# A change to a kernel

A Trainium2 kernel in raw Bass. Each change is traced through the code before it is run; then its result is given, and at the end why.

## The inputs

From the reference program:

~~~python
D_MODEL = 1024
BATCH = 1
SEQ = 256
DEPTH = 2
HEAD_DIM = 64
BRANCH_WIDTH = D_MODEL // 2
MIX_WIDTH = 2 * BRANCH_WIDTH
IN_WIDTH = 4 * MIX_WIDTH
N_HEADS_A = BRANCH_WIDTH // (2 * HEAD_DIM)
N_HEADS_B = BRANCH_WIDTH // HEAD_DIM
N_HEADS_C = BRANCH_WIDTH // HEAD_DIM
N_HEADS_D = BRANCH_WIDTH // HEAD_DIM
DIL_PAIRS = ((128, 1), (512, 4), (2048, 16))
MOBA_BLOCK = 256
MOBA_TOPK = 3
MOBA_CHUNK = 32
Q_BLOCK = 128
N_EVEN = (DEPTH + 1) // 2
N_ODD = DEPTH // 2
EPS = 1e-6
NEG_INF = -1e30
kernel_name = 'hybrid_diff_dilated_moba_stickbreak'
_drawn_inputs = setup_inputs
def setup_inputs(seed: int = 0) -> dict:
    key = jax.random.key(seed)
    ks = jax.random.split(key, 15)
    f32 = jnp.float32
    def nrm(k, shape, sd):
        return jax.random.normal(k, shape, f32) * sd
    return {
        'x': nrm(ks[0], (BATCH, SEQ, D_MODEL), 1.0),
        'c': nrm(ks[1], (BATCH, D_MODEL), 1.0),
        'norm_w': 1.0 + nrm(ks[2], (DEPTH, D_MODEL), 0.02),
        'w_mod': nrm(ks[3], (DEPTH, D_MODEL, 3 * D_MODEL), 0.5 * D_MODEL ** -0.5),
        'b_mod': nrm(ks[4], (DEPTH, 3 * D_MODEL), 0.02),
        'w_in': nrm(ks[5], (DEPTH, D_MODEL, IN_WIDTH), D_MODEL ** -0.5),
        'w_out': nrm(ks[6], (DEPTH, MIX_WIDTH, D_MODEL), MIX_WIDTH ** -0.5),
        'a_q_norm': 1.0 + nrm(ks[7], (N_EVEN, HEAD_DIM), 0.02),
        'a_k_norm': 1.0 + nrm(ks[8], (N_EVEN, HEAD_DIM), 0.02),
        'a_lambda': nrm(ks[9], (N_EVEN, 4, HEAD_DIM), 0.1),
        'a_subln': 1.0 + nrm(ks[10], (N_EVEN, 2 * HEAD_DIM), 0.02),
        'b_q_norm': 1.0 + nrm(ks[11], (N_EVEN, HEAD_DIM), 0.02),
        'b_k_norm': 1.0 + nrm(ks[12], (N_EVEN, HEAD_DIM), 0.02),
        'c_q_norm': 1.0 + nrm(ks[13], (N_ODD, HEAD_DIM), 0.02),
        'c_k_norm': 1.0 + nrm(ks[14], (N_ODD, HEAD_DIM), 0.02),
    }
def setup_inputs(seed=0):
    import zlib
    import numpy as np
    out = dict(_drawn_inputs(seed))
    spreads = {}
    factors = {'norm_w': 8.0,
     'b_mod': 3.503,
     'a_q_norm': 8.0,
     'a_k_norm': 8.0,
     'a_lambda': 8.0,
     'a_subln': 8.0,
     'b_q_norm': 8.0,
     'b_k_norm': 8.0,
     'c_q_norm': 8.0,
     'c_k_norm': 8.0}
    for name, (base, spread) in spreads.items():
        noise = np.random.default_rng([zlib.crc32(name.encode()), seed]).standard_normal(out[name].shape)
        drawn = base * np.exp(spread * noise) if base else spread * noise
        out[name] = __import__('jax').numpy.asarray(drawn.astype(out[name].dtype))
    for name, factor in factors.items():
        out[name] = (out[name] * factor).astype(out[name].dtype)
    return out
~~~

## The kernel

This version passes the check below. Parts that the changes do not touch are left out, as marked.

~~~python
import math
from contextlib import ExitStack
import concourse.bass as bass
from concourse import mybir
F32 = mybir.dt.float32
F32R = mybir.dt.float32r
BF16 = mybir.dt.bfloat16
ALU = mybir.AluOpType
ACT = mybir.ActivationFunctionType
AX = mybir.AxisListType
P = 128
D = 1024
S = 256
LAYERS = 2
KB = D // P
HD = 64
EPS = 1e-6
SCALE = HD ** -0.5
MASKED = 1e30
LAMBDA_INIT = 0.8 - 0.6 * math.exp(-0.3 * 0)
CHUNK = 512
UNIT = 256
KH = KB // 2
RAW = 6
PIECES = 3
AHEAD = 2
MAPW = 384
IN_UNITS = 16
UNITS = 20
SLOTS = 2 * UNITS
CHUNKS = UNITS // 2
ORDER = (1, 0, 2, 5, 4, 6, 3, 7)
K1, Q1, V1, K2, Q2, V2, G1, G2 = range(8)
FIRST_MAP = (11, 23)
FIRST_D = 21
TURN_LAG, PV_LAG = 2, 3
TRI_LAG, PV_LAG_D = 2, 3
GATE_AT = (26, 28, 30, 32)
SUBLN_AT = (24, 26)
MOD_CHUNKS = 8
MOD_AT = {(0, (3 + g if g < 20 else 13 + g)): divmod(g, 4) for g in range(24)}
MOD_AT.update({(1, 4 + 2 * g): divmod(24 + g, 4) for g in range(8)})
MOD_SUM_LAG = 2
MOD_SUM_AT = {(layer, h + MOD_SUM_LAG): i for (layer, h), (i, step) in MOD_AT.items() if step == 3}
MOD_PE = (3, 7)
R_C, R_NORM, R_BMOD = 0, KB, KB + LAYERS * KB
R_QK = R_BMOD + LAYERS * 3 * KB
R_SUBLN = R_QK + 6
ROWS = R_SUBLN + 1
C_ID, C_MEAN, C_HEAD, C_MEAN128, C_TRI, C_NEG = (P * i for i in range(6))
C_DIST, C_CAUSAL, C_DIL = (P * 6 + S * i for i in range(3))
C_LATE = 2 * P
CONSTS = P * 6 + S * 3
V_A, V_B, V_GATE = 0, 2 * KB, 4 * KB
V_QK = 6 * KB
V_SUBLN = V_QK + 6
V_CACT = V_SUBLN + 1
V_TMP = V_CACT + KB
V_LAM = V_TMP + 8
V_EPS = V_LAM + 8
V_N = V_EPS + 2
def work(h):
    if 0 <= h - 2 * IN_UNITS < 4:
        return IN_UNITS + h % 2, (h - 2 * IN_UNITS) // 2
    return h // 2, h % 2
def lo_first(layer, h):
    return h >= 2 * IN_UNITS or layer == 1 and h == 2 * IN_UNITS - 1
def stored_at(h):
    return [h - 36] if 36 <= h < 39 else []
def done(n):
    return SLOTS * (n // UNITS) + next(h for h in range(SLOTS) if work(h) == (n % UNITS, 1)) + 1
def maps_at(layer, h, lag=0):
    out = []
    for m in range(16 if layer == 0 else 8):
        if h == FIRST_MAP[m // 8] + m % 8 + lag - (m == 15 and lag == PV_LAG):
            out.append(m)
    return out
def sticks_at(layer, h, lag=0):
    h -= lag
    return [h - FIRST_D] if layer == 1 and 0 <= h - FIRST_D < 8 else []
def head_of(layer, m):
    if layer == 0 and m < 8:
        return m // 2 if m % 2 else None
    return m - 4 if layer == 0 else 12 + m
def normed(layer, u):
    return u < IN_UNITS and u // 2 in ((K1, Q1, K2, Q2) if layer == 0 else (K1, Q1))
def norms():
    out = []
    for layer in range(LAYERS):
        out.append((layer, -1, "rms", 0))
        for h in range(SLOTS):
            if h % 2 and h >= 3 and normed(layer, (h - 3) // 2):
                out.append((layer, h, "unit", (h - 3) // 2))
            if layer == 0 and h in SUBLN_AT:
                out.append((layer, h, "subln", SUBLN_AT.index(h)))
    return out
NORMS = norms()
def norm_at(layer, h):
    return [(j, kind, i) for j, (la, hh, kind, i) in enumerate(NORMS) if (la, hh) == (layer, h)]
def freed_by_vector(n):
    u = n % UNITS
    return u // 2 in (G1, G2) or u >= IN_UNITS
def frees(n, vector):
    return sum(freed_by_vector(i) == vector for i in range(n + 1))
SQUARED = [sum(kind != "rms" for _, _, kind, _ in NORMS[:j + 1]) for j in range(len(NORMS))]
UNIT_NORMS = [j for j, (_, _, kind, _) in enumerate(NORMS) if kind == "unit"]
def turned_by(layer, m):
    return m // 2 + 1 if layer == 0 and m < 8 else (m - 3 if layer == 0 else 13 + m)
def slope(layer, m):
    if layer == 0 and m < 8:
        return 2.0 ** (-8.0 * (m // 2 + 1) / 4)
    return 2.0 ** (-(m % 8 + 1))
def program(nc, x, w_mod, w_in, w_out, a_lambda, vectors, consts, out):
    with ExitStack() as ctx:
        def sb(name, shape, dt=F32):
            return ctx.enter_context(nc.sbuf_tensor(name, shape, dt))
        def bank(name):
            return ctx.enter_context(nc.psum_tensor(name, [P, 512], F32))
        def sem(name):
            return ctx.enter_context(nc.semaphore(name))
        raw = sb("raw", [P, RAW, KH, CHUNK])
        w_hi = sb("w_hi", [P, PIECES, KH, UNIT], F32R)
        w_lo = sb("w_lo", [P, PIECES, KH, UNIT], F32R)
        h_hi = sb("h_hi", [P, KB, S], F32R)
        h_lo = sb("h_lo", [P, KB, S], F32R)
        y_hi = sb("y_hi", [P, KB, S], F32R)
        y_lo = sb("y_lo", [P, KB, S], F32R)
        xT = sb("xT", [P, KB, S])
        y = sb("y", [P, KB, S])
        gates = sb("gates", [P, KB, S])
        kT = sb("kT", [P, 2, 4, S])
        qZ = sb("qZ", [P, 2, 8, S])
        val = sb("val", [P, 2, 2, CHUNK])
        n_raw = sb("n_raw", [P, 2, 512])
        n_sq = sb("n_sq", [P, 512])
        part_hi = sb("part_hi", [P, 2 * MAPW], F32R)
        part_lo = sb("part_lo", [P, 2 * MAPW], F32R)
        exact = sb("exact", [P, 4, P], F32R)
        n_y0 = sb("n_y0", [P, 512])
        n_t = sb("n_t", [P, 512])
        logits = sb("logits", [P, 2, 512])
        probs = sb("probs", [P, 3, 512])
        probsT = sb("probsT", [P, 2, 512])
        bias = sb("bias", [P, 2, S])
        lam = logits[:, 0, 0:4 * HD].rearrange("p (i d) -> p i d", i=4)
        acc_v = sb("acc_v", [P, CHUNK])
        acc_g = sb("acc_g", [P, 2, CHUNK])
        x_sum = acc_g[:, 0, 0:S]
        rows = sb("rows", [P, P])
        cols = sb("cols", [P, ROWS])
        v = sb("v", [P, V_N])
        cst = sb("cst", [P, CONSTS])
        mask_id = sb("mask_id", [P, P], BF16)
        mask_tri = sb("mask_tri", [P, P], BF16)
        stat = sb("stat", [P, 2, 8])
        dist, causal, dilated = (cst[:, o:o + S] for o in (C_DIST, C_CAUSAL, C_DIL))
        ident, mean, tri = (cst[:, o:o + P] for o in (C_ID, C_MEAN, C_TRI))
        head_mean_r, mean128_r, tri_r, neg_r = (exact[:, i, :] for i in range(4))
        sq_hi, sq_lo = part_hi[:, 0:512], part_lo[:, 0:512]
        sp_hi, sp_lo = ([t[:, i * MAPW:(i + 1) * MAPW] for i in range(2)] for t in (part_hi, part_lo))
        x_tok = y[:, :, :].rearrange("p a b -> p (a b)").rearrange("p (t f) -> p t f", t=2)
        out_tok = x_tok
        proj = [bank("proj0"), bank("proj1")]
        sumsq = bank("sumsq")
        score = [bank("score0"), bank("score1"), bank("turned")]
        turned = score[2]
        mixed = bank("mixed")
        final = score + [mixed]
        small = bank("small")
        def bank_of(n):
            u = n % UNITS
            return sumsq if u == IN_UNITS + 1 else proj[u % 2 if u < IN_UNITS + 2 else u - IN_UNITS - 2]
        raw_full = [sem(f"raw_full{i}") for i in range(RAW)]
        x_in, vec_in, lam_in = sem("x_in"), sem("vec_in"), sem("lam_in")
        cst_in, late_in = sem("cst_in"), sem("late_in")
        masks_ok = sem("masks_ok")
        zeroed = sem("zeroed")
        cols_T, cols_ok = sem("cols_T"), sem("cols_ok")
        act_c = sem("act_c")
        vec_c = sem("vec_c")
        xT_T, xT_ok = sem("xT_T"), sem("xT_ok")
        mod_v = sem("mod_v")
        mod_pe = sem("mod_pe")
        mod_part = sem("mod_part")
        mod_T, mod_ok = sem("mod_T"), sem("mod_ok")
        hi_done, lo_done = sem("hi_done"), sem("lo_done")
        xsq, x_rms, x_normed = sem("xsq"), sem("x_rms"), sem("x_normed")
        h_pre, h_hi_ok, h_ok = sem("h_pre"), sem("h_hi_ok"), sem("h_ok")
        half_done = sem("half_done")
        free_act, free_dve = sem("free_act"), sem("free_dve")
        exact_ok = sem("exact_ok")
        sq_full, sq_hi_ok = sem("sq_full"), sem("sq_hi_ok")
        sq_ok, ssq_ok = sem("sq_ok"), sem("ssq_ok")
        xsum = sem("xsum")
        sp_full_hi, sp_ok = sem("sp_full_hi"), sem("sp_ok")
        ln_ok, y0_ok, y0_sq = (sem(n) for n in ("ln_ok", "y0_ok", "y0_sq"))
        nt_ok, norm_ok = sem("nt_ok"), sem("norm_ok")
        g_step, ln_sigmoid = sem("g_step"), sem("ln_sigmoid")
        slope_ok, bias_ok = sem("slope_ok"), sem("bias_ok")
        score_ok, logit_ok, exp_ok, prob_ok = (sem(n) for n in ("score_ok", "logit_ok", "exp_ok", "prob_ok"))
# ... lines 201 to 208 left out
        needed = {("w", i): 4 * i - AHEAD for i in range(1, CHUNKS * LAYERS)}
        needed.update({("mod_g", i): SLOTS * layer + h for (layer, h), (i, step) in MOD_AT.items() if step == 0})
        chunks += sorted(needed, key=lambda key: (needed[key], key[0] != "w"))
        halves = [(kind, i, half) for kind, i in chunks for half in range(2)]
        place = {key: n for n, key in enumerate(halves)}
        def source(kind, i, half):
            if kind == "mod_v":
                w, col = w_mod[0], CHUNK * i
            elif kind == "mod_g":
                w, col = (w_mod[0], CHUNK * (4 + i)) if i < 2 else (w_mod[1], CHUNK * (i - 2))
            elif i % CHUNKS < IN_UNITS // 2:
                w, col = w_in[i // CHUNKS], CHUNK * ORDER[i % CHUNKS]
            else:
                w, col = w_out[i // CHUNKS], CHUNK * (i % CHUNKS - IN_UNITS // 2)
            return w[half * KH * P:(half + 1) * KH * P, col:col + CHUNK].rearrange("(k p) n -> p k n", p=P)
        def raw_block(kind, i, k):
            return raw[:, place[kind, i, k // KH] % RAW, k % KH, :]
        def raw_piece(piece):
            u, half = work(piece % SLOTS)
            chunk = CHUNKS * (piece // SLOTS) + u // 2
            return raw[:, place["w", chunk, half] % RAW, :, (u % 2) * UNIT:(u % 2 + 1) * UNIT]
        def wait_raw(eng, kind, i, half):
            n = place[kind, i, half]
            eng.wait_ge(raw_full[n % RAW], 16 * (n // RAW + 1))
# ... lines 233 to 263 left out
        def _(act):
# ... lines 265 to 269 left out
            for i in range(4):
                act.wait_ge(xT_T, i + 1)
                nc.scalar.activation(xT[:, 2 * i:2 * i + 2, :], proj[i % 2][:, :], ACT.Copy).then_inc(xT_ok, 1)
            def split_hi(piece):
                wait_raw(act, "w", piece // 4, work(piece % SLOTS)[1])
                if piece >= PIECES:
                    act.wait_ge(half_done, piece - PIECES + 1)
                nc.scalar.activation(w_hi[:, piece % PIECES, :, :], raw_piece(piece), ACT.Copy).then_inc(hi_done, 1)
            def norm_seed(j, width):
                act.wait_ge(ssq_ok, j + 1)
                if j:
                    act.wait_ge(norm_ok, j)
                nc.scalar.activation(n_y0[:, 0:width], sumsq[:, 0:width], ACT.Ln,
                                     bias=v[:, V_EPS:V_EPS + 1]).then_inc(ln_ok, 1)
                act.wait_ge(ln_ok, j + 1)
                nc.scalar.activation(n_y0[:, 0:width], n_y0[:, 0:width], ACT.Exp, scale=-0.5).then_inc(y0_ok, 1)
                act.wait_ge(y0_ok, j + 1)
                nc.scalar.activation(n_t[:, 0:width], n_y0[:, 0:width], ACT.Square).then_inc(y0_sq, 1)
            def take_unit(layer, u):
                n = UNITS * layer + u
                group, part = u // 2, u % 2
                b = proj[n % 2]
                act.wait_ge(half_done, done(n))
                if normed(layer, u):
# ... lines 294 to 310 left out
                else:
                    i = 2 * (group - G1) + part
                    act.wait_ge(h_ok, KB * (layer + 1))
                    nc.scalar.activation(gates[:, 2 * i:2 * i + 2, :],
                                         b[:, :].rearrange("p (a s) -> p a s", a=2), ACT.Abs).then_inc(g_step, 1)
                    g, steps = gates[:, 2 * i:2 * i + 2, :], 4 * (4 * layer + i)
                    act.wait_ge(g_step, steps + 1)
                    nc.scalar.activation(g, g, ACT.Exp, scale=-1.0).then_inc(g_step, 1)
                    act.wait_ge(g_step, steps + 2)
                    nc.scalar.activation(g, g, ACT.Ln, bias=1.0).then_inc(g_step, 1)
            def take_gates(layer, i):
                g = gates[:, 2 * i:2 * i + 2, :]
                act.wait_ge(ln_sigmoid, 4 * layer + i + 1)
                nc.scalar.activation(g, g, ACT.Exp).then_inc(g_step, 1)
            def square_x(layer, i):
                if layer:
                    act.wait_ge(free_dve, frees(UNITS * layer - 4 + i, True))
                    act.wait_ge(y_ok, 4 * layer)
                else:
                    act.wait_ge(xT_ok, i + 1)
                nc.scalar.activation(gates[:, 2 * i:2 * i + 2, :], xT[:, 2 * i:2 * i + 2, :], ACT.Square).then_inc(xsq, 1)
            def square_hi(layer, j, kind, i):
                if j > 1:
                    act.wait_ge(ssq_ok, j)
                if kind == "unit":
                    act.wait_ge(free_act, frees(UNITS * layer + i, False))
                    src = n_raw[:, UNIT_NORMS.index(j) % 2, :]
                else:
                    act.wait_ge(y_raw, 2 * i + 2)
                    src = y[:, 2 * i:2 * i + 2, :].rearrange("p a s -> p (a s)")
                nc.scalar.activation(sq_hi, src, ACT.Square).then_inc(sq_hi_ok, 1)
            def store_x(i):
                act.wait_ge(out_T, i + 1)
                act.wait_ge(y_lo_ok, 4 * LAYERS)
                nc.scalar.activation(out_tok[:, :, i * UNIT:(i + 1) * UNIT],
                                     final[i][:, :].rearrange("p (t f) -> p t f", t=2), ACT.Copy).then_inc(out_ok, 1)
            norm_of = {(la, i): j for j, (la, _, kind, i) in enumerate(NORMS) if kind == "unit"}
            for layer in range(LAYERS):
# ... lines 349 to 351 left out
                for k in range(KB):
                    if layer == 0 and k % KH == 0:
                        split_hi(k // KH)
                    act.wait_ge(h_pre, KB * layer + k + 1)
                    nc.scalar.activation(h_hi[:, k, :], gates[:, k, :], ACT.Identity,
                                         bias=v[:, V_B + KB * layer + k:V_B + KB * layer + k + 1]).then_inc(h_hi_ok, 1)
                for h in range(SLOTS):
                    if SLOTS * layer + h + AHEAD < SLOTS * LAYERS:
                        split_hi(SLOTS * layer + h + AHEAD)
                    for j, kind, i in norm_at(layer, h + 1):
                        square_hi(layer, j, kind, i)
                    if h % 2 and h < 2 * IN_UNITS:
                        take_unit(layer, h // 2)
                    if h % 2 == 0 and 2 * G1 < h // 2 <= IN_UNITS:
                        take_gates(layer, h // 2 - 1 - 2 * G1)
                    if layer == 0 and h == 1:
                        act.wait_ge(late_in, 16)
# ... lines 369 to 379 left out
                    for m in maps_at(layer, h, PV_LAG):
                        t = head_of(layer, m)
                        if t is not None and (layer == 0 and m < 8 or m % 2):
                            blk = m // 2
                            act.wait_ge(pv_ok, t + 1)
# ... lines 385 to 393 left out
                    for m in maps_at(layer, h):
                        M = 16 * layer + m
# ... lines 396 to 405 left out
                    for m in sticks_at(layer, h):
# ... lines 407 to 412 left out
                        nc.scalar.activation(logits[:, m % 2, 0:MAPW], logits[:, m % 2, 0:MAPW], ACT.Ln, bias=1.0).then_inc(d_ln, 1)
                    if layer < LAYERS - 1 and h > 2 * IN_UNITS and work(h - 1)[1]:
                        square_x(layer + 1, work(h - 1)[0] - IN_UNITS)
                    if h in GATE_AT:
                        i = GATE_AT.index(h)
# ... lines 418 to 424 left out
        def _(dve):
            steps = [0]
            def link(ins):
                steps[0] += 1
                ins.then_inc(dve_step, 1)
                dve.wait_ge(dve_step, steps[0])
            def col(i, n=1):
                return v[:, i:i + n]
# ... lines 433 to 436 left out
            dve.wait_ge(lam_in, 16)
            for i in range(2):
                j = nc.vector.tensor_tensor_reduce(out=n_t[:, 0:HD], in0=lam[:, 2 * i, :], in1=lam[:, 2 * i + 1, :],
                                                   scale=1.0, scalar=0.0, op0=ALU.mult, op1=ALU.add,
                                                   accum_out=col(V_LAM + i))
                if i == 0:
                    link(j)
            j.then_inc(vec_c, 1)
            dve.wait_ge(act_c, 1)
            dve.wait_ge(cols_ok, 1)
            link(nc.vector.tensor_scalar_add(col(V_CACT, KB), col(V_CACT, KB), 1.0))
            link(nc.vector.reciprocal(col(V_CACT, KB), col(V_CACT, KB)))
            nc.vector.tensor_tensor(col(V_CACT, KB), col(V_CACT, KB), cols[:, R_C:R_C + KB], ALU.mult).then_inc(vec_c, 1)
            dve.wait_ge(act_c, 2)
            nc.vector.scalar_tensor_tensor(out=col(V_LAM + 4), in0=col(V_LAM + 3), scalar=-LAMBDA_INIT,
                                           in1=col(V_LAM + 2), op0=ALU.add, op1=ALU.subtract)
            for i in range(6):
                f = 0.5 * SCALE if i % 2 == 0 else -0.5
                nc.vector.tensor_scalar_mul(col(V_QK + i), cols[:, R_QK + i:R_QK + i + 1], f)
            link(nc.vector.tensor_scalar_mul(col(V_SUBLN), cols[:, R_SUBLN:R_SUBLN + 1], -0.5 * (1.0 - LAMBDA_INIT)))
            def take_shift_scale(layer):
                o = 32 * layer
                b = R_BMOD + 3 * KB * layer
                nw = R_NORM + KB * layer
                nc.vector.tensor_tensor(col(V_B + KB * layer, KB), small[:, o:o + KB], cols[:, b:b + KB], ALU.add)
                link(nc.vector.tensor_tensor(col(V_TMP, KB), small[:, o + KB:o + 2 * KB],
                                             cols[:, b + KB:b + 2 * KB], ALU.add))
                link(nc.vector.scalar_tensor_tensor(out=col(V_TMP, KB), in0=col(V_TMP, KB), scalar=1.0,
                                                    in1=cols[:, nw:nw + KB], op0=ALU.add, op1=ALU.mult))
                return nc.vector.tensor_scalar_mul(col(V_A + KB * layer, KB), col(V_TMP, KB), -0.5)
            def take_gate(layer):
                o = 32 * layer + 2 * KB
                b = R_BMOD + 3 * KB * layer + 2 * KB
                return nc.vector.tensor_tensor(col(V_GATE + KB * layer, KB), small[:, o:o + KB],
                                               cols[:, b:b + KB], ALU.add)
            def split_lo(piece):
                dve.wait_ge(hi_done, piece + 1)
                nc.vector.tensor_tensor(w_lo[:, piece % PIECES, :, :], raw_piece(piece),
                                        w_hi[:, piece % PIECES, :, :], ALU.subtract).then_inc(lo_done, 1)
            def refine(j, width, signal=None):
                dve.wait_ge(y0_sq, j + 1)
                nc.vector.scalar_tensor_tensor(out=n_t[:, 0:width], in0=sumsq[:, 0:width], scalar=EPS,
                                               in1=n_t[:, 0:width], op0=ALU.add, op1=ALU.mult).then_inc(nt_ok, 1)
                dve.wait_ge(nt_ok, j + 1)
                i = nc.vector.scalar_tensor_tensor(out=n_t[:, 0:width], in0=n_t[:, 0:width], scalar=-3.0,
                                                   in1=n_y0[:, 0:width], op0=ALU.add, op1=ALU.mult)
                if signal is None:
                    link(i)
                else:
                    i.then_inc(signal, 1)
            dve.wait_ge(vec_c, 2)
            for i in range(4):
                acc = acc_g[:, i % 2, :]
                if i >= 2:
                    dve.wait_ge(mod_T, i - 1)
                blocks = [k for k in range(KB) if k not in MOD_PE]
                for k in blocks:
                    if k % KH == 0:
                        wait_raw(dve, "mod_v", i, k // KH)
                    w = raw_block("mod_v", i, k)
                    if k == 0:
                        j = nc.vector.tensor_scalar_mul(acc, w, col(V_CACT))
                    else:
                        j = nc.vector.scalar_tensor_tensor(out=acc, in0=w, scalar=col(V_CACT + k),
                                                           in1=acc, op0=ALU.mult, op1=ALU.add)
                    if k + 1 in MOD_PE:
                        j.then_inc(mod_v, 1)
                        dve.wait_ge(mod_v, 2 * i + 1 + k // KH)
                    else:
                        link(j)
                if i == 1:
                    refine(0, S, x_rms)
            dve.wait_ge(mod_T, 4)
            take_shift_scale(0).then_inc(mod_ok, 1)
            dve.wait_ge(mod_ok, 1)
            def norm_unit(j, layer, u):
                refine(j, 512)
                r = UNIT_NORMS.index(j)
                grp, part = u // 6, u % 2
                is_k = u // 2 in (K1, K2)
                w = V_QK + 4 * layer + 2 * grp + is_k
                if is_k:
                    i = nc.vector.scalar_tensor_tensor(
                        out=kT[:, grp, 2 * part:2 * part + 2, :],
                        in0=n_raw[:, r % 2, :].rearrange("p (a s) -> p a s", a=2), scalar=col(w),
                        in1=n_t[:, :].rearrange("p (a s) -> p a s", a=2), op0=ALU.mult, op1=ALU.mult)
                else:
                    dve.wait_ge(zeroed, 4)
                    for odd in range(2):
                        half = slice(HD * odd, HD * odd + HD)
                        i = nc.vector.scalar_tensor_tensor(
                            out=qZ[half, grp, 4 * part + odd:4 * part + 4:2, :],
                            in0=n_raw[half, r % 2, :].rearrange("p (a s) -> p a s", a=2), scalar=v[half, w:w + 1],
                            in1=n_t[half, :].rearrange("p (a s) -> p a s", a=2), op0=ALU.mult, op1=ALU.mult)
                i.then_inc(norm_ok, 1)
            def norm_subln(j, i):
                refine(j, 512)
                nc.vector.scalar_tensor_tensor(
                    out=y[:, 2 * i:2 * i + 2, :], in0=y[:, 2 * i:2 * i + 2, :], scalar=col(V_SUBLN),
                    in1=n_t[:, :].rearrange("p (a s) -> p a s", a=2), op0=ALU.mult, op1=ALU.mult).then_inc(norm_ok, 1)
            for layer in range(LAYERS):
                if layer:
                    refine(norm_at(layer, -1)[0][0], S)
                for k in range(KB + 1):
                    if layer == 0 and k in (0, KH):
                        split_lo(k // KH)
                    if layer and k < KB:
                        nc.vector.scalar_tensor_tensor(
                            out=gates[:, k, :], in0=xT[:, k, :], scalar=col(V_A + KB * layer + k),
                            in1=n_t[:, 0:S], op0=ALU.mult, op1=ALU.mult).then_inc(h_pre, 1)
                    if k:
                        dve.wait_ge(h_hi_ok, KB * layer + k)
                        nc.vector.scalar_tensor_tensor(
                            out=h_lo[:, k - 1, :], in0=gates[:, k - 1, :], scalar=col(V_B + KB * layer + k - 1),
                            in1=h_hi[:, k - 1, :], op0=ALU.add, op1=ALU.subtract).then_inc(h_ok, 1)
                dve.wait_ge(h_ok, KB * (layer + 1))
                nc.vector.tensor_copy(col(V_TMP), col(V_EPS)).then_inc(norm_ok, 1)
                if layer:
                    nc.vector.tensor_scalar_mul(mask_id[:, :], ident, MASKED)
                    nc.vector.tensor_copy(mask_tri[:, :], tri).then_inc(masks_ok, 1)
                for h in range(SLOTS):
                    u = h // 2
                    n = UNITS * layer + u
                    for j, kind, i in norm_at(layer, h - 1) if h else []:
                        if kind == "unit":
                            norm_unit(j, layer, i)
                        else:
                            norm_subln(j, i)
                    if lo_first(layer, h) and SLOTS * layer + h + AHEAD < SLOTS * LAYERS:
                        split_lo(SLOTS * layer + h + AHEAD)
                    if h % 2 and u < IN_UNITS and u // 2 in (G1, G2):
                        i = u - 2 * G1
                        g = gates[:, 2 * i:2 * i + 2, :]
                        dve.wait_ge(g_step, 4 * (4 * layer + i) + 3)
                        nc.vector.scalar_tensor_tensor(
                            out=g, in0=proj[n % 2][:, :].rearrange("p (a s) -> p a s", a=2), scalar=0.0, in1=g,
                            op0=ALU.min, op1=ALU.subtract).then_inc(ln_sigmoid, 1)
                    if h % 2 == 0 and 2 * G1 < u <= IN_UNITS:
                        i = u - 1 - 2 * G1
                        g = gates[:, 2 * i:2 * i + 2, :]
                        dve.wait_ge(g_step, 4 * (4 * layer + i) + 4)
                        nc.vector.tensor_tensor(g, proj[(n - 1) % 2][:, :].rearrange("p (a s) -> p a s", a=2), g,
                                                ALU.mult).then_inc(free_dve, 1)
                        dve.wait_ge(free_dve, frees(n - 1, True))
                    if h >= 2 * IN_UNITS and work(h)[1]:
                        i = work(h)[0] - IN_UNITS
                        dve.wait_ge(half_done, SLOTS * layer + h + 1)
                        for fb in range(2):
                            k = 2 * i + fb
                            s = nc.vector.scalar_tensor_tensor(
                                out=xT[:, k, :], in0=bank_of(UNITS * layer + IN_UNITS + i)[:, fb * S:(fb + 1) * S],
                                scalar=col(V_GATE + KB * layer + k), in1=xT[:, k, :], op0=ALU.mult, op1=ALU.add)
                        s.then_inc(free_dve, 1)
                    for m in maps_at(layer, h):
                        M = 16 * layer + m
                        dve.wait_ge(score_ok, M + 1)
                        dve.wait_ge(bias_ok, M + 1)
                        if M >= 2:
                            dve.wait_ge(exp_ok, M - 1)
                        for tile, (cs, bs) in enumerate(((slice(0, P), slice(P, S)), (slice(P, MAPW), slice(0, S)))):
                            i = nc.vector.tensor_tensor_reduce(
                                out=logits[:, M % 2, cs], in0=score[M % 2][:, cs], in1=bias[:, M % 2, bs],
                                scale=1.0, scalar=3e38, op0=ALU.add, op1=ALU.min,
                                accum_out=stat[:, M % 2, tile:tile + 1])
                        i.then_inc(logit_ok, 1)
                    if h in GATE_AT:
                        i = GATE_AT.index(h)
                        ys = y[:, 2 * i:2 * i + 2, :]
                        dve.wait_ge(y_raw, 8 * layer + 2 * i + 2)
                        nc.vector.tensor_tensor(ys, ys, gates[:, 2 * i:2 * i + 2, :], ALU.mult).then_inc(y_ok, 1)
                    if not lo_first(layer, h) and SLOTS * layer + h + AHEAD < SLOTS * LAYERS:
                        split_lo(SLOTS * layer + h + AHEAD)
                    if (layer, h) in MOD_AT:
                        i, step = MOD_AT[layer, h]
                        k = KH * (step // 2) + 2 + step % 2
                        w = raw_block("mod_g", i, k)
                        if step % 2 == 0:
                            wait_raw(dve, "mod_g", i, step // 2)
                        if step == 0:
                            if i:
                                dve.wait_ge(pool_step, 9 * i)
                            j = nc.vector.tensor_scalar_mul(acc_v[:, :], w, col(V_CACT + k))
                        else:
                            j = nc.vector.scalar_tensor_tensor(out=acc_v[:, :], in0=w, scalar=col(V_CACT + k),
                                                               in1=acc_v[:, :], op0=ALU.mult, op1=ALU.add)
                        if step % 2 == 0:
                            link(j)
                        else:
                            j.then_inc(mod_part, 1)
                            dve.wait_ge(mod_part, 2 * i + 1 + step // 2)
                    for m in maps_at(layer, h):
                        M = 16 * layer + m
                        dve.wait_ge(exp_ok, M + 1)
                        st = stat[:, M % 2, :]
                        link(nc.vector.reciprocal(st[:, 4:6], st[:, 2:4]))
                        for tile, cs in enumerate((slice(0, P), slice(P, MAPW))):
                            if layer == 0 and m < 8 and m % 2:
                                if tile == 0:
                                    link(nc.vector.tensor_scalar_mul(st[:, 6:8], st[:, 4:6], col(V_LAM + 4)))
                                i = nc.vector.scalar_tensor_tensor(
                                    out=probs[:, M % 3, cs], in0=probs[:, M % 3, cs], scalar=st[:, 6 + tile:7 + tile],
                                    in1=probs[:, (M - 1) % 3, cs], op0=ALU.mult, op1=ALU.add)
                            else:
                                i = nc.vector.tensor_scalar_mul(probs[:, M % 3, cs], probs[:, M % 3, cs],
                                                                st[:, 4 + tile:5 + tile])
                        i.then_inc(prob_ok, 1)
                        dve.wait_ge(prob_ok, M + 1)
                    for m in sticks_at(layer, h):
                        dve.wait_ge(d_ln, m + 1)
                        if m >= 3:
                            dve.wait_ge(d_tri, m - 2)
                        else:
                            dve.wait_ge(turn_ok, 20)
                        nc.vector.scalar_tensor_tensor(
                            out=probs[:, m % 3, 0:MAPW], in0=score[m % 3][:, 0:MAPW], scalar=0.0,
                            in1=logits[:, m % 2, 0:MAPW], op0=ALU.max, op1=ALU.add).then_inc(d_sp, 1)
                    if h in GATE_AT:
                        i = GATE_AT.index(h)
                        dve.wait_ge(y_hi_ok, 4 * layer + i + 1)
                        nc.vector.tensor_tensor(y_lo[:, 2 * i:2 * i + 2, :], y[:, 2 * i:2 * i + 2, :],
                                                y_hi[:, 2 * i:2 * i + 2, :], ALU.subtract).then_inc(y_lo_ok, 1)
                    i = MOD_SUM_AT.get((layer, h))
                    if i in (1, 5, 7):
                        dve.wait_ge(mod_T, 5 + i)
                        if i == 5:
                            take_shift_scale(1).then_inc(mod_ok, 1)
                        else:
                            take_gate(layer).then_inc(mod_ok, 1)
                        dve.wait_ge(mod_ok, 2 + (1, 5, 7).index(i))
        @block.gpsimd
        def _(pool):
            for grp in range(2):
                for odd in range(2):
                    nc.gpsimd.memset(qZ[HD * (1 - odd):HD * (2 - odd), grp, odd::2, :], 0.0).then_inc(zeroed, 1)
                    pool.wait_ge(zeroed, 2 * grp + odd + 1)
            def square(layer, h):
                for j, kind, i in norm_at(layer, h):
                    if kind == "unit":
                        pool.wait_ge(free_act, frees(UNITS * layer + i, False))
                        src = n_raw[:, UNIT_NORMS.index(j) % 2, :]
                    else:
                        pool.wait_ge(y_raw, 2 * i + 2)
                        src = y[:, 2 * i:2 * i + 2, :].rearrange("p a s -> p (a s)")
                    nc.gpsimd.tensor_tensor(n_sq[:, :], src, src, ALU.mult).then_inc(sq_full, 1)
                    pool.wait_ge(sq_full, SQUARED[j])
                    pool.wait_ge(sq_hi_ok, SQUARED[j])
                    nc.gpsimd.tensor_tensor(sq_lo, n_sq[:, :], sq_hi, ALU.subtract).then_inc(sq_ok, 1)
                    pool.wait_ge(sq_ok, SQUARED[j])
            def split_softplus(m):
                pool.wait_ge(d_sp, m + 1)
                if m >= 2:
                    pool.wait_ge(d_tri, m - 1)
                else:
                    pool.wait_ge(ssq_ok, len(NORMS))
                sp = probs[:, m % 3, 0:MAPW]
                nc.gpsimd.tensor_copy(sp_hi[m % 2], sp).then_inc(sp_full_hi, 1)
                pool.wait_ge(sp_full_hi, m + 1)
                nc.gpsimd.tensor_tensor(sp_lo[m % 2], sp, sp_hi[m % 2], ALU.subtract).then_inc(sp_ok, 1)
            def make_bias(layer, m):
                M = 16 * layer + m
                if M >= 2:
                    pool.wait_ge(logit_ok, M - 1)
                mask = dilated if layer == 0 and m >= 8 else causal
                nc.gpsimd.tensor_scalar(bias[:, M % 2, :], dist, slope(layer, m), 0.0, ALU.mult, ALU.add).then_inc(slope_ok, 1)
                pool.wait_ge(slope_ok, M + 1)
                nc.gpsimd.tensor_tensor(bias[:, M % 2, :], bias[:, M % 2, :], mask, ALU.add).then_inc(bias_ok, 1)
            pool.wait_ge(x_rms, 1)
            pool.wait_ge(xT_ok, 4)
            pool.wait_ge(nt_ok, 1)
            for k in range(KB):
                nc.gpsimd.tensor_tensor(gates[:, k, :], xT[:, k, :], n_t[:, 0:S], ALU.mult).then_inc(x_normed, 1)
            pool.wait_ge(mod_ok, 1)
            for k in range(KB):
                pool.wait_ge(x_normed, k + 1)
                nc.gpsimd.tensor_scalar(gates[:, k, :], gates[:, k, :], v[:, V_A + k:V_A + k + 1], 0.0,
                                        ALU.mult, ALU.add).then_inc(h_pre, 1)
            pool.wait_ge(late_in, 16)
            for layer in range(LAYERS):
                for h in range(SLOTS):
                    square(layer, h + 1)
                    for m in maps_at(layer, h + 1):
                        make_bias(layer, m)
                    if (layer, h) in MOD_AT:
                        i, step = MOD_AT[layer, h]
                        k = KH * (step // 2) + step % 2
                        w = raw_block("mod_g", i, k)
                        acc = acc_g[:, i % 2, :]
                        scalar = v[:, V_CACT + k:V_CACT + k + 1]
                        if step % 2 == 0:
                            wait_raw(pool, "mod_g", i, step // 2)
                        if step == 0:
                            pool.wait_ge(mod_T, 3 + i)
                            nc.gpsimd.tensor_scalar(acc, w, scalar, 0.0, ALU.mult, ALU.add).then_inc(pool_step, 2)
                            pool.wait_ge(pool_step, 9 * i + 2)
                        else:
                            nc.gpsimd.tensor_scalar(w, w, scalar, 0.0, ALU.mult, ALU.add).then_inc(pool_step, 1)
                            pool.wait_ge(pool_step, 9 * i + 2 * step + 1)
                            nc.gpsimd.tensor_tensor(acc, acc, w, ALU.add).then_inc(pool_step, 1)
                        if step == 3:
                            pool.wait_ge(pool_step, 9 * i + 8)
                            pool.wait_ge(mod_part, 2 * i + 2)
                            nc.gpsimd.tensor_tensor(acc, acc, acc_v[:, :], ALU.add).then_inc(pool_step, 1)
                    for m in sticks_at(layer, h):
                        split_softplus(m)
                if layer < LAYERS - 1:
                    pool.wait_ge(mod_T, 5 + 4)
                    for k in range(1, KB - 2):
                        pool.wait_ge(xsq, 4 * (layer + 1) + k // 2 + 1)
                        so_far = gates[:, 0, :] if k == 1 else x_sum
                        nc.gpsimd.tensor_tensor(x_sum, so_far, gates[:, k, :], ALU.add).then_inc(xsum, 1)
                        pool.wait_ge(xsum, k)
                    pool.wait_ge(ssq_ok, norm_at(layer + 1, -1)[0][0] + 1)
        @block.tensor
        def _(pe):
            def mm(o, a, b, start, stop):
                return nc.tensor.matmul(o, a, b, start=start, stop=stop, skip_group_check=True)
            def mm3(o, a_hi, a_lo, b_hi, b_lo, start, stop):
                mm(o, a_hi, b_hi, start, False)
                mm(o, a_hi, b_lo, False, False)
                return mm(o, a_lo, b_hi, False, stop)
            def mod_columns(acc, layer, i, start=True):
                for f in range(4):
                    o = 32 * layer + 4 * i + f
                    s = mm(small[:, o:o + 1], acc[:, f * P:(f + 1) * P], v[:, V_EPS + 1:V_EPS + 2], start, True)
                s.then_inc(mod_T, 1)
            def x_mean_squares(layer):
                if layer:
                    pe.wait_ge(nt_ok, norm_at(layer, -1)[0][0])
                    pe.wait_ge(free_dve, frees(UNITS * layer - 3, True))
                    pe.wait_ge(xsum, KB - 3)
                    mm(sumsq[:, 0:S], mean, x_sum, True, False)
                for k in range(KB - 2 if layer else 0, KB):
                    if k % 2 == 0:
                        pe.wait_ge(xsq, 4 * layer + k // 2 + 1)
                    s = mm(sumsq[:, 0:S], mean, gates[:, k, :], k == 0, k == KB - 1)
                s.then_inc(ssq_ok, 1)
            pe.wait_ge(cst_in, 16)
# ... lines 774 to 776 left out
            for i in range(4):
                if i >= 2:
                    pe.wait_ge(xT_ok, i - 1)
                for a in range(2):
                    for t in range(2):
                        s = nc.tensor.transpose(proj[i % 2][:, a * S + t * P:a * S + (t + 1) * P],
                                                x_tok[:, t, (2 * i + a) * P:(2 * i + a + 1) * P], ident)
                s.then_inc(xT_T, 1)
# ... lines 785 to 800 left out
            def mean_squares(j, kind):
                pe.wait_ge(exact_ok, 1)
                if j:
                    pe.wait_ge(nt_ok, j)
                pe.wait_ge(sq_ok, SQUARED[j])
                ones = head_mean_r if kind == "unit" else mean128_r
                mm(sumsq[:, :], ones, sq_hi, True, False)
                mm(sumsq[:, :], ones, sq_lo, False, True).then_inc(ssq_ok, 1)
            def turn(layer, m, t):
                M = 16 * layer + m
                pe.wait_ge(prob_ok, M + 1)
                if t:
                    pe.wait_ge(probsT_ok, t)
                for b in range(3):
                    s = nc.tensor.transpose(turned[:, b * P:(b + 1) * P], probs[:, M % 3, b * P:(b + 1) * P], ident)
                s.then_inc(turn_ok, 1)
            def mix(layer, m, t):
                grp, wide = m // 8, layer == 0 and m < 8
                hh = m % 8
                if wide:
                    o, f = mixed[:, :], slice(P * (hh // 2), P * (hh // 2) + P)
                else:
                    o, f = mixed[HD * (hh % 2):HD * (hh % 2) + HD, :], slice(HD * hh, HD * hh + HD)
                if wide or m % 2 == 0:
                    pe.wait_ge(y_raw, 8 * layer + m // 2)
                mm(o[:, 0:S], val[:, grp, 0, f], probsT[:, t % 2, 0:S], True, False)
                mm(o[:, P:S], val[:, grp, 1, f], probsT[:, t % 2, S:MAPW], False, True).then_inc(pv_ok, 1)
            def scores(layer, m):
                M = 16 * layer + m
                grp, hh = m // 8, m % 8
                if m % 8 == 0:
                    pe.wait_ge(norm_ok, max(j for j in UNIT_NORMS if NORMS[j][0] == layer and NORMS[j][3] // 6 == grp) + 1)
                if M >= 2:
                    pe.wait_ge(logit_ok, M - 1)
                q, k = qZ[:, grp, hh, :], kT[:, grp, hh // 2, :]
                mm(score[M % 2][:, 0:P], q[:, 0:P], k[:, 0:P], True, True)
                mm(score[M % 2][:, P:MAPW], q[:, P:S], k[:, 0:S], True, True).then_inc(score_ok, 1)
# ... lines 838 to 850 left out
            def stick_sums(m):
                pe.wait_ge(sp_ok, m + 1)
                for part in (sp_hi[m % 2], sp_lo[m % 2]):
                    mm(score[m % 3][:, 0:MAPW], tri_r, part, False, False)
                    s = mm(score[m % 3][:, P:S], neg_r, part[:, S:MAPW], False, part is sp_lo[m % 2])
                s.then_inc(d_tri, 1)
            def project(layer, h):
# ... lines 858 to 861 left out
                pe.wait_ge(lo_done, piece + 1)
                if half == 0 and u == IN_UNITS + 1:
                    pe.wait_ge(nt_ok, sum(la <= layer for la, _, _, _ in NORMS))
                elif half == 0 and n >= 2:
                    was = IN_UNITS - 1 + UNITS * layer if u == IN_UNITS + 3 else n - 2
                    if freed_by_vector(was):
                        pe.wait_ge(free_dve, frees(was, True))
                    else:
                        pe.wait_ge(free_act, frees(was, False))
                parts = ((0, 1), (2, 3)) if u in (0, IN_UNITS, IN_UNITS + 1) else ((0, 1, 2, 3),)
                for kks in parts:
                    for side in range(2):
                        o = b[:, side * UNIT:(side + 1) * UNIT]
                        f = slice(side * P, (side + 1) * P)
                        for kk in kks:
                            k = 4 * half + kk
                            start, stop = k == 0 and side == 0, k == KB - 1
                            if u >= IN_UNITS:
                                if u <= IN_UNITS + 1 and side == 0:
                                    pe.wait_ge(y_lo_ok, 4 * layer + k // 2 + 1)
                                s = mm3(o, wh[:, kk, f], wl[:, kk, f], y_hi[:, k, :], y_lo[:, k, :], start, stop)
# ... lines 883 to 919 left out
            def turn_x(i):
                pe.wait_ge(free_dve, frees(UNITS * LAYERS - 4 + i, True))
                for t in range(2):
                    for f in range(2):
                        s = nc.tensor.transpose(final[i][:, (2 * t + f) * P:(2 * t + f + 1) * P],
                                                xT[:, 2 * i + f, t * P:(t + 1) * P], ident)
                s.then_inc(out_T, 1)
            for layer in range(LAYERS):
                if layer:
                    x_mean_squares(layer)
                for h in range(SLOTS):
                    if h < 2 * IN_UNITS:
                        project(layer, h)
                        attend(layer, h)
# ... lines 934 to 940 left out
def constants():
    import numpy as np
    p, col = np.arange(P)[:, None], np.arange(S)[None, :]
    d = P + p - col
    count = sum(((d % dil == 0) & (d <= window)).astype(int) for window, dil in ((128, 1), (512, 4), (2048, 16)))
    inside = (d >= 0) & (count > 0)
    f = np.arange(P)[None, :]
    parts = [p == f, np.full((P, P), 1.0 / D), (p // HD == f // HD) / HD, np.full((P, P), 1.0 / P),
             -1.0 * (p >= f), np.full((P, P), -1.0),
             d, np.where(d >= 0, 0.0, MASKED), np.where(inside, -np.log(np.maximum(count, 1)), MASKED)]
    return np.concatenate([np.asarray(a, np.float32) for a in parts], axis=1)
def small_vectors(inputs):
    import numpy as np
    rows = [np.reshape(inputs[name], (-1, P)) for name in ("c", "norm_w", "b_mod")]
    rows += [np.concatenate([inputs[f"{g}_{qk}_norm"]] * 2, axis=1) for g in "abc" for qk in "qk"]
    rows += [inputs["a_subln"]]
    used = np.concatenate(rows, axis=0)
    return np.concatenate([used, np.zeros((P - len(used), P), used.dtype)], axis=0)
def kernel(**inputs):
# ... lines 960 to 966 left out
    args = [nc.dram_tensor(name, a.shape, mybir.dt.from_np(a.dtype), kind="ExternalInput").ap()
            for name, a in arrays.items()]
    out = nc.dram_tensor("out_x", (1, S, D), F32, kind="ExternalOutput").ap()
# ... lines 970 to 972 left out
~~~

## The check

Each version is built for the chip and then run in the instruction-level simulator with its race detector on. The run must end, and the outputs must be finite and agree with the reference within bounds. A version can fail by a data race, a semaphore race, a deadlock, NaN or inf, wrong values, a read of memory that it has not written, or a refusal by the build. The simulator fills memory that was never written with NaN and refuses most reads of bytes that still belong to an earlier tile.

## Change 1, to the kernel above

~~~diff
--- before.py
+++ after.py
@@ -38,7 +38,7 @@
 GATE_AT = (26, 28, 30, 32)
 SUBLN_AT = (24, 26)
 MOD_CHUNKS = 8
-MOD_AT = {(0, (3 + g if g < 20 else 13 + g)): divmod(g, 4) for g in range(24)}
+MOD_AT = {(0, (2 + 5 * g // 4 if g < 16 else 18 + g - 16 if g>99 else 17 + g)): divmod(g, 4) for g in range(24)}
 MOD_AT.update({(1, 4 + 2 * g): divmod(24 + g, 4) for g in range(8)})
 MOD_SUM_LAG = 2
 MOD_SUM_AT = {(layer, h + MOD_SUM_LAG): i for (layer, h), (i, step) in MOD_AT.items() if step == 3}
~~~

### Trace

1. One hunk. The layer-0 entries of `MOD_AT` move, and with them `MOD_SUM_AT`, `needed` (the load order in `raw`), the Vector and Pool `mod_g` slots, and the counts on `pool_step`, `mod_part`, `mod_T`, `mod_ok`. No shape, bank, operand or engine changes.

2. The conditional is evaluated by hand. For g<16 the slot is 2+(5g)//4: 2,3,4,5, 7,8,9,10, 12,13,14,15, 17,18,19,20. For g≥16, `g>99` is never true, so the slot is 17+g: 33,34,35,36, 37,38,39,40. The before-version gave 3..22 and 33..36. All keys are distinct, so nothing is overwritten in the dict.

3. Does the earlier load order starve anything? With `needed` = 4i-2 for w and 2, 7, 12, 17, 33, 37 for mod_g, the chunk order is w1, g0, w2, g1, w3, g2, w4, g3, w5, w6, w7, w8, g4, w9, g5, w10, w11, g6. Six halves of `raw` hold three chunks.
   - w3 takes g0's place: g0 is consumed by h=5 and w3 is split from h=10.
   - g1 takes w1's place: w1's pieces are split at h=2..5 and g1 is read from h=7.
   - w5 takes g2's place: g2 ends at h=15 and w5 starts at h=18.
   - w10 takes g4's place: g4 ends at h=36 and piece 40 is split at h=38.

   The wait lines of load are left out, but these printed distances leave no cycle up to here.

4. Do the accumulator waits hold for chunks 0..4? Sums fall at h=7, 12, 17, 22, 38. Pool's `pool.wait_ge(mod_T, 3 + i)` for i=2 at h=12 needs 5, given by chunk 0's sum at 7; for i=4 at h=33 it needs 7, given by chunk 2's sum at 17. Chunk 5 at h=37 needs 8, given by chunk 3's sum at 22. `take_gate(0)` comes at h=12, before its use at h≥32. The PE side in attend is left out; these numbers give it no new conflict.

5. Does the last entry ever run? g=23 gives key (0, 40) with `divmod(23, 4)` = (5, 3). The loops are `for h in range(SLOTS)` with SLOTS = 40, so h ends at 39 and layer 1 uses keys (1, h). Step 3 of chunk 5 is issued by neither Vector nor Pool. `MOD_SUM_AT` puts chunk 5 at (0, 42), also never reached.

6. What depends on it? Vector's only printed call of `take_shift_scale(1)` is under `if i == 5:`. It alone writes `col(V_A + KB, KB)` and `col(V_B + KB, KB)`: columns 8..15 and 24..31 of `v`. `take_shift_scale(0)` writes columns 0..7 and 16..23. Lines 433 to 436 are left out; no printed line initializes the whole of `v`.

7. Does Vector reach the read? At layer 1 it runs `refine(...)`, fed by `x_mean_squares(1)`. Pool's `pool.wait_ge(mod_T, 5 + 4)` needs 9, met by chunk 4's sum at h=38. `xsq` comes from the ordinary `square_x`. Nothing there waits for chunk 5. Then `scalar=col(V_A + KB * layer + k)` with layer=1, k=0 reads column 8, which has no printed writer. The wait on `mod_ok` that would have guarded it sits in the unreachable branch. ScalarE's `bias=v[:, V_B + KB * layer + k...]` follows with column 24. The simulator fills those bytes with NaN.

8. Would a hang come first? Pool's chunks 0..4 give 45; chunk 5's three steps give 6, so 51. At (1, 4), chunk 6 step 0 adds 2 for 53, then `pool.wait_ge(pool_step, 9 * i + 2)` wants 56; Vector wants 54 from `dve.wait_ge(pool_step, 9 * i)`. Both stay unmet. g6 would also reuse g5's raw halves, the second of them not fully consumed. All of this lies at h=4 of layer 1 or in loads needed at that point, after the layer-1 modulation of step 7 has been issued.

9. Ranking: the unwritten scalar is read on every schedule before layer 1's first projection, since `h_pre` gates `h_hi`. A certain deadlock lies behind it if the run goes on, and NaN would flow through `gates` and `h_hi`. The forecast is a failure first met as a read of never-written columns of `v`, with the hang as the alternative.

Verdict before the run: it reads memory that it has not written, or goes out of bounds (chance of passing: 2 in 100).

### Result

The version read memory that it had not written, or went out of bounds.

~~~text
RuntimeError: Attempt to read data for sbuf tensor v (id: 34) accessed memory that's uninitialized
~~~

## Trying a fix

Steps 5 to 7 found it: the uninitialized tensor `v` is the modulation columns that only `take_shift_scale(1)` writes, and chunk 5's sum falls at slot 42, past 39. The g≥16 offset must put step 3 at 37 or earlier; 13 + g gives 36.

~~~diff
--- before.py
+++ after.py
@@ -39,5 +39,5 @@
 SUBLN_AT = (24, 26)
 MOD_CHUNKS = 8
-MOD_AT = {(0, (2 + 5 * g // 4 if g < 16 else 18 + g - 16 if g>99 else 17 + g)): divmod(g, 4) for g in range(24)}
+MOD_AT = {(0, (2 + 5 * g // 4 if g < 16 else 13 + g)): divmod(g, 4) for g in range(24)}
 MOD_AT.update({(1, 4 + 2 * g): divmod(24 + g, 4) for g in range(8)})
 MOD_SUM_LAG = 2
~~~

Chunk 4 runs at 29 to 32 and chunk 5 at 33 to 36, with sums at 34 and 38, so `pool_step` reaches 54 before layer 1. In `raw`, g4 follows w5, g5 follows w7 (free at 29), and w9 follows g4 (free at 32, needed at 34). The main risk is a left-out load or PE wait tied to the old order; the spread slots of chunks 0 to 3 stay. Chance of passing: 88 in 100.

The patched version passed the check.

The patched version passed (simulator only; not run on a chip). The pass confirms that chunk 5 ending at slot 36, with its sum at 38, supplies the missing columns, and that the load and PE order which the forecast called its main risk holds. It cures the fault. It gives up the later slots of the change: chunk 4 is now at 29 to 32 instead of 33 to 36, and chunk 5 at 33 to 36 instead of 37 to 40. In the same line `14 + g` would end at 37 with the sum at 39, untried.

## Why change 1 failed

A schedule key outside the loop range is work silently dropped: Vector and Pool look up `(layer, h)` inside `for h in range(SLOTS)`, so an entry past the last slot is never issued. Vector's wait on `mod_ok` for these columns sits in the dropped branch and goes with it. Later waits by count, such as Vector's and Pool's on `pool_step` in layer 1, would notice the missing work, but these come after the read. The rule comes from the code. Before the change these lines were protected by `13 + g`, whose last key was 36 and whose last sum, two slots later, was 38.

A chip would be harmed (not run). Layer 1 would be modulated by whatever SBUF held. By the code's counts, `pool_step` would then stop at 53 or below, short of Vector's 54 and Pool's 56.

The trace in hindsight. The forecast was right. Step 5 decided it, and steps 6 and 7 hold. The result settles that no left-out line fills the columns of `v` that were read, and that no hang came before the read. Step 3 on loads, and PE's part in steps 4 and 7, rested partly on left-out lines of load and attend. Step 8's hang was not run; in the patched version its condition is gone, since all six layer-0 chunks complete and give 54.

To carry over. When a schedule dictionary keyed by loop slot is respaced, compute its last key, and the last key of any table derived from it by a lag, against the loop's bound; then list what the dropped entries alone would have written or signalled.
